# A change to a kernel

A Trainium2 kernel in raw Bass. Each change is traced through the code before it is run; then its result is given, and at the end why.

## The inputs

From the reference program:

~~~python
D_MODEL = 1024
BATCH = 1
SEQ = 512
DEPTH = 2
CHUNK = 64
HEAD_DIM = 64
ROPE_THETA = 10000.0
RMS_EPS = 1e-6
A_Q_HEADS = 8
A_KV_HEADS = 2
A_WINDOW = 128
A_WINDOW_CHUNKS = A_WINDOW // CHUNK
B_HEADS = 4
B_LEFT_CHUNKS = 8
REL_CLIP = 128
C_HEADS = 4
C_BLOCK = 128
D_FF = 2816
CONV_WIDTH = 3
A_Q = A_Q_HEADS * HEAD_DIM
A_KV = A_KV_HEADS * HEAD_DIM
B_HD = B_HEADS * HEAD_DIM
C_HD = C_HEADS * HEAD_DIM
IN_SPLITS = [A_Q, A_KV, A_KV, B_HD, B_HD, B_HD, C_HD, C_HD, C_HD, C_HEADS]
N_IN = sum(IN_SPLITS)
N_BRANCH = 3
kernel_name = "hybrid_gated_swa_chunkrel_fox_convglu"
_drawn_inputs = setup_inputs
def setup_inputs(seed: int = 0) -> dict:
    key = jax.random.key(seed)
    ks = jax.random.split(key, 20)
    f32 = jnp.float32
    def nrm(k, shape, scale):
        return jax.random.normal(k, shape, f32) * scale
    L = DEPTH
    return {
        "x": nrm(ks[0], (BATCH, SEQ, D_MODEL), 1.0),
        "norm1_g": 1.0 + nrm(ks[1], (L, D_MODEL), 0.02),
        "w_in": nrm(ks[2], (L, D_MODEL, N_IN), D_MODEL ** -0.5),
        "b_f": 3.0 + nrm(ks[3], (L, C_HEADS), 0.5),
        "sinks": nrm(ks[4], (L, A_Q_HEADS), 0.5),
        "rel_bias": nrm(ks[5], (L, B_HEADS, 2 * REL_CLIP + 1), 0.1),
        "w_gate": nrm(ks[6], (L, D_MODEL, N_BRANCH * D_MODEL), D_MODEL ** -0.5),
        "b_gate": nrm(ks[7], (L, N_BRANCH * D_MODEL), 0.02),
        "w_br_a": nrm(ks[8], (L, A_Q, D_MODEL), A_Q ** -0.5),
        "w_br_b": nrm(ks[9], (L, B_HD, D_MODEL), B_HD ** -0.5),
        "w_br_c": nrm(ks[10], (L, C_HD, D_MODEL), C_HD ** -0.5),
        "w_out": nrm(ks[11], (L, D_MODEL, D_MODEL), D_MODEL ** -0.5),
        "norm2_g": 1.0 + nrm(ks[12], (L, D_MODEL), 0.02),
        "w_up": nrm(ks[13], (L, D_MODEL, 2 * D_FF), D_MODEL ** -0.5),
        "conv_w": nrm(ks[14], (L, CONV_WIDTH, 2 * D_FF), CONV_WIDTH ** -0.5),
        "conv_b": nrm(ks[15], (L, 2 * D_FF), 0.02),
        "w_down": nrm(ks[16], (L, D_FF, D_MODEL), D_FF ** -0.5),
        "final_g": 1.0 + nrm(ks[17], (D_MODEL,), 0.02),
    }
def setup_inputs(seed=0):
    import zlib
    import numpy as np
    out = dict(_drawn_inputs(seed))
    spreads = {}
    factors = {'norm1_g': 5.404,
     'sinks': 8.0,
     'rel_bias': 6.722,
     'b_gate': 8.0,
     'norm2_g': 2.786,
     'final_g': 2.873}
    for name, (base, spread) in spreads.items():
        noise = np.random.default_rng([zlib.crc32(name.encode()), seed]).standard_normal(out[name].shape)
        drawn = base * np.exp(spread * noise) if base else spread * noise
        out[name] = __import__('jax').numpy.asarray(drawn.astype(out[name].dtype))
    for name, factor in factors.items():
        out[name] = (out[name] * factor).astype(out[name].dtype)
    return out
~~~

## The kernel

This version passes the check below. Parts that the changes do not touch are left out, as marked.

~~~python
from contextlib import ExitStack
import concourse.bass as bass
import numpy as np
from concourse import mybir
F32 = mybir.dt.float32
F32R = mybir.dt.float32r
ACT = mybir.ActivationFunctionType
ALU = mybir.AluOpType
P = 128
L = 2
S = 512
D = 1024
C = D // P
T = S // P
HD = 64
Q_SCALE = HD ** -0.5
EPS = 1e-6
A_PAIRS, B_PAIRS, C_PAIRS = 4, 2, 2
PAIRS = A_PAIRS + B_PAIRS + C_PAIRS
REL_CLIP = 128
# ... lines 21 to 28 stand in the diff
RAW = 4
SPL = 2
SLOT = 8 * P
# ... lines 32 to 35 left out
MIX = WIN + GATES + WOUT
NMIX = len(MIX)
NUP = 2 * FF
NDOWN = 2 * 2 * C
UNITS = NMIX + NUP + NDOWN
PROJ_K = (A_PAIRS, B_PAIRS, C_PAIRS)
PROJ_K0 = (0, A_PAIRS, A_PAIRS + B_PAIRS)
Q_WIN = {0: 0, 1: 1, 2: 2, 3: 3, 6: 4, 7: 5, 12: 6, 13: 7}
# ... lines 44 to 60 left out
NPROB = TURN + 1
# ... lines 62 to 67 left out
def steps_per_unit():
    last_a = NA + PV
    done = [0 if u < 6 else min(last_a, round(last_a * (u - 6) / 13)) for u in range(20)]
    done += [last_a + min(NSTEP - NA, round((NSTEP - NA) * (u - 19) / 24)) for u in range(20, NMIX)]
    first = [0] + done[:-1]
# ... lines 73 to 89 left out
NBANK = 4
# ... lines 91 to 101 left out
        for part in range(2):
# ... lines 103 to 107 left out
    return np.concatenate([parts[n] for n in CONST_AT], 1).astype(np.float32)
# ... lines 109 to 137 left out
    def __init__(self, sem, per_layer, head=0):
        self.sem, self.per_layer, self.head = sem, per_layer, head
    def at(self, layer, n):
        return layer * self.per_layer + (n + 1 + self.head)
def build(nc, A):
    with ExitStack() as ctx:
        def sb(name, shape, dt=F32):
            return ctx.enter_context(nc.sbuf_tensor(name, shape, dt))
        def ps(name):
            return ctx.enter_context(nc.psum_tensor(name, [P, S], F32))
        def sem(name):
            return ctx.enter_context(nc.semaphore(name))
# ... lines 150 to 153 left out
        act2 = sb("act2", [P, HALVES[0], 2, S], F32R)
# ... lines 155 to 157 left out
        raw = sb("raw", [P, RAW, SLOT])
        whi = sb("whi", [P, SPL, SLOT], F32R)
        wlo = sb("wlo", [P, SPL, SLOT], F32R)
        rt = sb("rt", [P, S])
        tab = sb("tab", [P, 2, S])
        fq = sb("fq", [P, 4, S], F32R)
        fk = sb("fk", [P, S], F32R)
        rel = sb("rel", [P, 4, S])
        prob = [sb(f"prob{i}", [P, S]) for i in range(NPROB)]
        probT = sb("probT", [P, 2, TURNED])
        v_odd = sb("v_odd", [P, CHUNKS // 2 - 1, P])
        tmp = [sb(f"tmp{i}", [P, S]) for i in range(2)]
        consts = sb("consts", [P, CONST_COLS])
        def const(name):
            at, n = CONST_AT[name]
            return consts[:, at:at + n]
# ... lines 174 to 180 stand in the diff
        gate_b = sb("gate_b", [P, 3 * C])
        wf = sb("wf", [P, C, 4])
        wf_g = sb("wf_g", [P, C, 4])
        blank = sb("blank", [P, 2 * P], F32R)
        stat = sb("stat", [P, 2, T])
        mx = sb("mx", [P, 8])
        nmx = sb("nmx", [P, 8])
        sums = sb("sums", [P, 8])
        sink_e = sb("sink_e", [P, 8])
        rsum = sb("rsum", [P, 8])
# ... lines 191 to 203 stand in the diff
        acc = [q[:, m, :] for m in range(6)] + [k[:, 0, :], v[:, 0].rearrange("p t d -> p (t d)")]
        MERGED_AT = [0, 1, 2, 3, 4, 5, 8, 9]
        def pair(x):
            return x.rearrange("p (i n) -> p i n", i=2)
        ka_st = act2[:, PAIRS:PAIRS + 2]
# ... lines 209 to 222 left out
        bank = [ps(f"dense{i}") for i in range(NBANK)]
        bank_s = [ps("scores0"), ps("scores1")]
        bank_t = ps("turned")
        bank_y = ps("branch")
        bank_r = [bank_s[0], bank_s[1], bank_t, bank_y]
        raw_in = [sem(f"raw_in{i}") for i in range(RAW)]
# ... lines 229 to 243 left out
        w_lo = signal("w_lo", UNITS, RAW)
        used = signal("used", UNITS, SPL)
        group = signal("group", 12)
        h_mid = signal("h_mid", C)
        h_new = signal("h_new", 2 * C, C)
# ... lines 249 to 251 left out
        ssum_done = signal("ssum_done", 2 * C, C)
# ... lines 253 to 297 left out
        hp = signal("hp", 2 * FF)
# ... lines 299 to 303 left out
        silu = signal("silu", FF)
        glu = signal("glu", FF)
        glu_hi = signal("glu_hi", FF)
        glu_lo = signal("glu_lo", FF, 2)
        f_blank = sem("f_blank")
# ... lines 309 to 326 stand in the diff
        def wait_alone(eng, name, sem_, value):
            eng.wait_ge(sem_, value)
            eng.sem_inc(past_wait[name], 1)
        def gain(row, m):
            return gains[:, dsl(row * C + m, 1)]
# ... lines 332 to 340 left out
        for n_, u_ in enumerate(MIX):
            for kind_, c_, g_ in AHEAD[n_]:
                freed[g_] = (v_done, c_) if kind_ == "v" else freed[g_ - NBANK]
            for i_, g_ in enumerate(INSIDE[n_]):
# ... lines 345 to 351 left out
                else:
                    freed[g_] = (h_new, u_[1])
        block = ctx.enter_context(nc.Block())
# ... lines 355 to 367 stand in the diff
            def load_x(c):
                sp.dma_start(h[:, c, :], A["x"][:, c, :]).then_inc(x_in_s[c], 16)
            load_x(1)
            load_x(3)
            sp.dma_start(raw[:, 0, SLOT // 2:SLOT], A["w_in"][0, 0, :, SLOT // 2:SLOT]).then_inc(raw_in[0], 16)
# ... lines 373 to 383 left out
            def load_second():
                for i in range(2):
                    cols = slice(i * (SLOT // 2), (i + 1) * (SLOT // 2))
# ... lines 387 to 391 left out
            def load_next_first(l):
                sp.wait_ge(w_lo.sem, w_lo.at(l, UNITS - RAW))
                sp.dma_start(raw[:, 0, :], A["w_in"][l + 1, 0]).then_inc(raw_in[0], 16)
            def load_up(l, f, s, chunk):
                back = RAW if not isinstance(f, int) or f >= 2 else 2
                wait_alone(sp, "sp", w_lo.sem, w_lo.at(l, NMIX + f - back))
                sp.dma_start(raw[:, s, :], A["w_up"][l, dsl(chunk, 1)].rearrange("u p n -> p (u n)")).then_inc(raw_in[s], 16)
            def load_up_pair(l, half, j, jj):
                f = UP0[half] + 2 * j
                for i in range(2):
# ... lines 402 to 408 stand in the diff
                    sp.dma_start(raw[:, s, 0:cols], A[f"w_down{half}"][l, 2 * m + part]).then_inc(raw_in[s], 16)
            def load_layer_head(l):
                sp.wait_ge(scores.sem, scores.at(l, -1))
                sp.dma_start(tab[:, :, :], A["rotary"]).then_inc(tab_in, 16)
                sp.wait_ge(wf_s.sem, wf_s.at(l, -1))
                sp.dma_start(wf[:, :, :], A["w_f"][l]).then_inc(wf_in, 16)
                sp.wait_ge(gate_t.sem, gate_t.at(l, -1))
                sp.dma_start(small[:, :], A["small"][l]).then_inc(small_in, 16)
            def place_forget(l):
                sp.wait_ge(f_lo.sem, f_lo.at(l, 0))
                sp.wait_ge(f_blank, 1)
                for i in range(2):
                    for f in range(4):
                        row = F_ROW[f] + i
                        sp.dma_start(fq[row:row + 1, f, :].bitcast(F32), f_part[i][f:f + 1, :].bitcast(F32)).then_inc(f_rows, 16)
                    for s in range(2):
                        row = F_ROW[s] + 2 + i
                        sp.dma_start(fk[row:row + 33:32, :].bitcast(F32), f_part[i][s:s + 3:2, :].bitcast(F32)).then_inc(f_rows, 16)
# ... lines 427 to 441 stand in the diff
                        load_second()
                    elif n > 0:
                        load_mixer(l, n)
                    if l == 0 and n == 2:
                        sp.dma_start(consts[:, :], A["consts"]).then_inc(const_in, 16)
# ... lines 447 to 452 left out
                for half in range(2):
                    for j in range(2):
                        load_up_pair(l, half, j, j)
# ... lines 456 to 473 stand in the diff
            pe.sem_inc(used.sem, used.head)
            pe.sem_inc(turned.sem, turned.head)
# ... lines 476 to 478 left out
            def split_mm(out, col, s, xhi, xlo, start, stop, m=P):
                a, b = whi[:, s, col:col + m], wlo[:, s, col:col + m]
                mm(out, a, xhi, start=start, stop=False)
                mm(out, a, xlo, start=False, stop=False)
                return mm(out, b, xhi, start=False, stop=stop)
# ... lines 484 to 616 left out
            def mixer_unit(l, n):
                u, s = MIX[n], n % SPL
                tiles = mixer_tiles(u)
# ... lines 620 to 626 left out
                done = 0
# ... lines 628 to 663 left out
            def up_pair(l, half, j, jj, first):
                f = UP0[half] + 2 * j
                for i in range(2):
                    pe.wait_ge(w_lo.sem, w_lo.at(l, NMIX + f + i))
                    lead = first and half == 0
                    if not isinstance(j, int) or j >= 2:
                        before = (hp, 2 * (PAIR0[half] + j) + i - NBANK)
                    else:
                        before = (h_mid if half else h_new, C - NBANK + 2 * j + i)
# ... lines 673 to 679 stand in the diff
                        pe.wait_ge(hp.sem, hp.at(l, 2 * (PAIR0[half] + HALVES[half]) - NBANK + m))
                    elif part == 0:
                        done = (h_mid.sem, h_mid.at(l, m - NBANK)) if half == 0 else (h_new.sem, h_new.at(l, C + m - NBANK))
                        pe.wait_ge(*done)
                    for c in range(nk):
                        ch = part * nk + c
                        if m == 0:
                            pe.wait_ge(glu_lo.sem, glu_lo.at(l, PAIR0[half] + ch))
# ... lines 688 to 759 stand in the diff
            for l in range(L):
                for n in range(NMIX):
# ... lines 762 to 765 left out
                for half in range(2):
                    for j in range(2):
                        up_pair(l, half, j, j, j == 0)
# ... lines 769 to 778 stand in the diff
            act.sem_inc(p_t.sem, p_t.head)
            act.sem_inc(gate_t.sem, gate_t.head)
            def split_hi(l, n, s, r, arrived, cols):
                act.wait_ge(raw_in[r], arrived)
                act.wait_ge(used.sem, used.at(l, n - SPL))
                fn(whi[:, s, 0:cols], raw[:, r, 0:cols], ACT.Copy).then_inc(w_hi.sem, 1)
            def split_hi_mixer(l, n):
                split_hi(l, n, n % SPL, raw_slot(n), raw_value(l, n), unit_cols(MIX[n]))
            def split_hi_ffn(l, f, r, cols):
                split_hi(l, NMIX + f, r % SPL, r, raw_value_ffn(l, f, r), cols)
# ... lines 789 to 791 left out
            def square(m, ready, free_sq):
                act.wait_ge(h_new.sem, ready)
                if free_sq is not None:
                    act.wait_ge(ssum_done.sem, free_sq)
                fn(sq[m % 2][:, :], h[:, m, :], ACT.Square).then_inc(sq_done.sem, 1)
# ... lines 797 to 816 left out
            def first_square(c):
                if c >= 2:
                    act.wait_ge(ssum_done.sem, c - 1)
                to = ssum if c == 0 else sq[c % 2]
# ... lines 821 to 842 left out
            def split_qk_hi(l, item):
                kind, c, s, to = item
# ... lines 845 to 857 left out
            def step_exp_a(l, i):
# ... lines 859 to 862 left out
                for s in range(2):
                    last = fn(prob[i % NPROB][:, s * P:s * P + w], bank_s[i % 2][:, s * P:s * P + w], ACT.Exp,
                              bias=nmx[:, r + s:r + s + 1], accum_out=sums[:, r + s:r + s + 1])
                act.wait_ge(s_sink.sem, s_sink.at(l, i))
                fn(sink_e[:, r:r + 2], sink_e[:, r:r + 2], ACT.Exp).then_inc(s_exp.sem, 1)
            def step_exp(l, i):
# ... lines 869 to 873 left out
                fn(prob[i % NPROB][:, 0:w], prob[i % NPROB][:, 0:w], ACT.Exp, bias=nmx[:, r:r + 1],
                   accum_out=sums[:, r:r + 1]).then_inc(s_exp.sem, 1)
# ... lines 876 to 901 left out
            def rotate(l, n):
# ... lines 903 to 906 left out
                scale = Q_SCALE if n in Q_WIN else 1.0
# ... lines 908 to 931 left out
            def conv_tap2(l, i, jj, pair):
                act.wait_ge(hp.sem, hp.at(l, 2 * pair + i))
                act.wait_ge(glu_lo.sem, glu_lo.at(l, pair - 2))
                fn(cv[i][jj], hpad[i][jj][:, 2:HP], ACT.Identity, scale=cpar(l, i * FF + pair, 2),
                   bias=cpar(l, i * FF + pair, 3)).then_inc(tap2.sem, 1)
            def up_pair(l, half, j, jj, before):
# ... lines 938 to 943 left out
                if before:
                    gated(l, half, j - 1, 1 - jj)
            def gated(l, half, j, jj):
                pair = PAIR0[half] + j
                conv_tap2(l, 1, jj, pair)
                act.wait_ge(tap0.sem, tap0.at(l, 2 * pair))
# ... lines 950 to 978 stand in the diff
                        split_hi_ffn(l, 0, 0, SLOT)
                    elif (l, n) == (0, 0):
                        act.wait_ge(second_in, 16)
                        fn(whi[:, 1, 0:SLOT // 2], raw[:, 1, 0:SLOT // 2], ACT.Copy).then_inc(second_hi, 1)
                        act.wait_ge(raw_in[1], 16)
                        fn(whi[:, 1, SLOT // 2:SLOT], raw[:, 1, SLOT // 2:SLOT], ACT.Copy).then_inc(w_hi.sem, 1)
# ... lines 985 to 1016 left out
                for half in range(2):
# ... lines 1018 to 1022 left out
                        root(l, 1)
                    up_pair(l, half, 1, 1, True)
# ... lines 1025 to 1079 stand in the diff
            dve.sem_inc(w_lo.sem, w_lo.head)
            dve.sem_inc(s_max.sem, s_max.head)
# ... lines 1082 to 1085 left out
            dve.sem_inc(glu_lo.sem, glu_lo.head)
# ... lines 1087 to 1105 left out
            def split_lo_mixer(l, n):
                split_lo(l, n, n % SPL, raw_slot(n), unit_cols(MIX[n]))
            def split_lo_ffn(l, f, r, cols):
                split_lo(l, NMIX + f, r % SPL, r, cols)
# ... lines 1110 to 1144 left out
            def split_qk_lo(l, n, item):
                kind, c, s, to = item
# ... lines 1147 to 1257 left out
            def after(l, n):
# ... lines 1259 to 1264 left out
                if u[0] == "win":
                    i = u[1]
                    if i in ROPE:
                        scale = Q_SCALE if i in Q_WIN else 1.0
# ... lines 1269 to 1317 left out
            def hp_evac(l, half, i, j, jj):
                dve.wait_ge(used.sem, used.at(l, NMIX + UP0[half] + 2 * j + i))
                ve.tensor_tensor(hpad[i][jj][:, 2:HP], bank[2 * jj + i][:, :], rt[:, :], ALU.mult).then_inc(hp.sem, 1)
            def taps(l, half, i, j, jj):
                pair = PAIR0[half] + j
                e = 2 * pair + i
                dve.wait_ge(tap2.sem, tap2.at(l, e))
                ve.scalar_tensor_tensor(out=cv[i][jj], in0=hpad[i][jj][:, 1:HP - 1], scalar=cpar(l, i * FF + pair, 1),
                                        in1=cv[i][jj], op0=ALU.mult, op1=ALU.add).then_inc(tap1.sem, 1)
                dve.wait_ge(tap1.sem, tap1.at(l, e))
                ve.scalar_tensor_tensor(out=cv[i][jj], in0=hpad[i][jj][:, 0:S], scalar=cpar(l, i * FF + pair, 0),
                                        in1=cv[i][jj], op0=ALU.mult, op1=ALU.add).then_inc(tap0.sem, 1)
            def gated(l, half, j, jj):
                pair = PAIR0[half] + j
                taps(l, half, 1, j, jj)
                dve.wait_ge(tanh.sem, tanh.at(l, pair))
                ve.scalar_tensor_tensor(out=th[jj], in0=th[jj], scalar=1.0, in1=cv[0][jj],
                                        op0=ALU.add, op1=ALU.mult).then_inc(silu.sem, 1)
                dve.wait_ge(silu.sem, silu.at(l, pair))
                dve.wait_ge(tap0.sem, tap0.at(l, 2 * pair + 1))
                ve.scalar_tensor_tensor(out=th[jj], in0=th[jj], scalar=0.5, in1=cv[1][jj],
                                        op0=ALU.mult, op1=ALU.mult).then_inc(glu.sem, 1)
            def gated_lo(l, half, j, jj):
                pair = PAIR0[half] + j
                dve.wait_ge(glu_hi.sem, glu_hi.at(l, pair))
# ... lines 1343 to 1349 stand in the diff
                                 ALU.add).then_inc(h_new.sem if half else h_mid.sem, 1)
            def up_pair(l, half, j, jj, before, before2):
# ... lines 1352 to 1366 left out
                if before:
                    gated(l, half, j - 1, 1 - jj)
                if before or half == 1:
                    hp_evac(l, half, 0, j, jj)
# ... lines 1371 to 1399 stand in the diff
            for l in range(L):
                for n in range(NMIX):
                    if n + 1 == NMIX:
                        split_lo_ffn(l, 0, 0, SLOT)
                    elif (l, n) == (0, 0):
                        dve.wait_ge(second_hi, 1)
                        ve.tensor_tensor(wlo[:, 1, 0:SLOT // 2], raw[:, 1, 0:SLOT // 2],
                                         whi[:, 1, 0:SLOT // 2].bitcast(F32), ALU.subtract).then_inc(second_lo, 1)
# ... lines 1408 to 1458 left out
                for half in range(2):
                    last = HALVES[half] - 1
                    up_pair(l, half, 0, 0, False, False)
                    up_pair(l, half, 1, 1, True, False)
# ... lines 1463 to 1473 stand in the diff
                            gated_lo(l, half, last - 1, 0)
                            taps(l, half, 0, last, 1)
                            hp_evac(l, half, 1, last, 1)
                        if u == 1:
                            gated(l, half, last, 1)
                        if u == 2:
                            gated_lo(l, half, last, 1)
# ... lines 1481 to 1512 stand in the diff
                if m == 0:
                    wait_alone(pool, "pool", sq_done.sem, ready)
                    nc.gpsimd.tensor_copy(ssum[:, :], sq[0][:, :]).then_inc(ssum_done.sem, 1)
                else:
                    pool.wait_ge(sq_done.sem, ready)
                    pool.wait_ge(ssum_done.sem, own)
                    nc.gpsimd.tensor_tensor(ssum[:, :], ssum[:, :], sq[m % 2][:, :], ALU.add).then_inc(ssum_done.sem, 1)
            zeros = k[:, 4, 0:2 * P]
            nc.gpsimd.memset(zeros, 0.0).then_inc(wf_zero, 1)
            pool.wait_ge(wf_zero, 1)
# ... lines 1523 to 1536 stand in the diff
    a = {name: np.ascontiguousarray(x) for name, x in inputs.items()}
    def chunks(x):
        x = x.reshape(*x.shape[:-1], -1, P)
        return np.moveaxis(x, -1, 0)
    norms = np.stack([a["norm1_g"], a["norm2_g"]], 1).reshape(2 * L, D)
# ... lines 1542 to 1550 left out
    def tiles(w, cols):
        w = w.reshape(L, w.shape[1] // P, P, w.shape[2] // cols, cols)
        return w.transpose(0, 3, 2, 1, 4).reshape(L, w.shape[3], P, -1)
    heads = [h * HD + i for p in range(A_PAIRS) for h in (p, p + A_PAIRS) for i in range(HD)]
    w_in = np.concatenate([a["w_in"][:, :, heads], a["w_in"][:, :, len(heads):18 * P]], 2)
    w_f = a["w_in"][:, :, 18 * P:18 * P + 4].reshape(L, C, P, 4).swapaxes(1, 2)
# ... lines 1557 to 1572 stand in the diff
    }
    nc = bacc.Bacc("TRN2", target_bir_lowering=False, num_devices=1, dynamic_dma_scratch_size=1024)
    aps = {}
# ... lines 1576 to 1582 stand in the diff
~~~

## The check

Each version is built for the chip and then run in the instruction-level simulator with its race detector on. The run must end, and the outputs must be finite and agree with the reference within bounds. A version can fail by a data race, a semaphore race, a deadlock, NaN or inf, wrong values, a read of memory that it has not written, or a refusal by the build. The simulator fills memory that was never written with NaN and refuses most reads of bytes that still belong to an earlier tile.

## Change 1, to the kernel above

~~~diff
--- before.py
+++ after.py
@@ -21,8 +21,6 @@
 D_FF = 2816
 FF = D_FF // P
 HALVES = (12, 10)
-LAST_GROUPS = HALVES[1] // 2
-LAST_UNITS = 2 * LAST_GROUPS
 NEG = -1e30
 LOWEST = -3e38
 WARM = 19
@@ -174,7 +172,7 @@
         ident, mean = const("ident"), const("mean")
         mask_b, mask_c = const("mask_b"), const("mask_c")
         frow, own_half, eps = const("frow"), const("own_half"), const("eps")
-        first = sb("first", [P, SLOT // 2 + 2 * L * C])
+        first = sb("first", [P, SLOT // 2 + (2 * L + 1) * C])
         gains = first[:, SLOT // 2:]
         conv = sb("conv", [P, L * 2 * FF * 4])
         small = sb("small", [P, 3 * C + 9])
@@ -191,13 +189,10 @@
         nsink = sb("nsink", [P, 4])
         hi_f = hg[:, 0].bitcast(F32)
         x_in = q[:, :, :].rearrange("p c s -> p (c s)").rearrange("p (t d) -> p t d", t=T)
-        out_st = x_in
+        y_out = q
         sq = [probT[:, i, 0:S] for i in range(2)]
         ssum = prob[2]
         f_lin, f_aux, f_min, f_cum = prob[0], prob[1], prob[2], probT[:, 0, 0:S]
-        y_sum = [[prob[t][:, :] for t in range(T)], [rel[:, t, :] for t in range(T)]]
-        y_gained = [out_st[:, t, 0:S] for t in range(T)]
-        gain_row, junk = tab[:, :, :].rearrange("p i s -> p (i s)"), tmp[0][:, :]
         rot, vt = tmp, tmp[1]
         q_st = [act2[:, p] for p in range(PAIRS)]
         f_part = [act2[0:4, PAIRS - 1, i, :] for i in range(2)]
@@ -309,18 +304,17 @@
         f_rows = sem("f_rows")
         wf_zero = sem("wf_zero")
         fin_mm = sem("fin_mm")
-        fin_tr = sem("fin_tr")
-        fin_res = sem("fin_res")
-        fin_sum = sem("fin_sum")
+        fin_h = sem("fin_h")
         fin_sq = sem("fin_sq")
-        fin_left = sem("fin_left")
-        fin_bias = sem("fin_bias")
-        fin_yg = sem("fin_yg")
+        fin_add = sem("fin_add")
+        fin_ms = sem("fin_ms")
         fin_root = sem("fin_root")
         fin_rec = sem("fin_rec")
-        gain_row_in = sem("gain_row_in")
+        fin_rt = sem("fin_rt")
+        fin_copy = sem("fin_copy")
+        fin_g = sem("fin_g")
         o_fin_v = sem("o_fin_v")
-        o_fin_a = sem("o_fin_a")
+        o_fin_p = sem("o_fin_p")
         stored = sem("stored")
         dsl = bass.ds
         past_wait = {e: sem(f"past_wait_{e}") for e in ("sp", "dve", "pool")}
@@ -355,13 +349,16 @@
         UP0 = (0, 2 * HALVES[0] + 2 * C)
         DOWN0 = (2 * HALVES[0], 2 * FF + 2 * C)
         PAIR0 = (0, HALVES[0])
-        def down_order(half):
+        def down_order(half, last=False):
             u = 0
-            for m4 in range(0, C, 4):
+            for block_of in (range(0, 4), range(4, C - 1), range(C - 1, C)) if last else (range(0, 4), range(4, C)):
                 for part in range(2):
-                    for m in range(m4, m4 + 4):
+                    for m in block_of:
                         yield u, m, part
                         u += 1
+        NDOWN_LAST = 2 * (C - 1)
+        bank_f = [[bank_y, bank_s[1]], [bank[0], bank[1]]]
+        SIDES = [slice(0, 2 * P), slice(2 * P, S)]
         @block.sync
         def _(sp):
             sp.dma_start(first[:, :], A["first"]).then_inc(half_in, 16)
@@ -402,7 +399,7 @@
                     load_up(l, f + i, (2 * jj + i) % RAW, i * FF + PAIR0[half] + j)
             def load_down(l, half):
                 cols = HALVES[half] // 2 * P
-                for u, m, part in down_order(half):
+                for u, m, part in down_order(half, (l, half) == (L - 1, 1)):
                     f = DOWN0[half] + u
                     s = f % RAW
                     sp.wait_ge(w_lo.sem, w_lo.at(l, NMIX + f - RAW))
@@ -427,15 +424,6 @@
             def load_rel(l):
                 sp.wait_ge(s_neg.sem, s_neg.at(l, -1))
                 sp.dma_start(rel[:, :, :], A["rel"][l]).then_inc(relrow_in, 16)
-            def load_down_last(l):
-                for u in range(LAST_UNITS):
-                    f = DOWN0[1] + u
-                    s = f % RAW
-                    sp.wait_ge(w_lo.sem, w_lo.at(l, NMIX + f - RAW))
-                    sp.dma_start(raw[:, s, :], A["w_down_last"][u]).then_inc(raw_in[s], 16)
-                    if u == RAW:
-                        sp.wait_ge(used.sem, used.at(l, NMIX + DOWN0[1] - 1))
-                        sp.dma_start(gain_row, A["gain_row"]).then_inc(gain_row_in, 16)
             for l in range(L):
                 for n in range(NMIX):
                     if (l, n) == (0, 1):
@@ -456,18 +444,18 @@
                     with sp.Fori(1, HALVES[half] // 2) as it:
                         for jj in range(2):
                             load_up_pair(l, half, it * 2 + jj, jj)
-                    if (l, half) == (L - 1, 1):
-                        load_down_last(l)
-                    else:
-                        load_down(l, half)
+                    load_down(l, half)
                 if l + 1 < L:
                     load_next_first(l)
-            for t in range(T):
-                for half in range(1 if t == T - 1 else 0, 2):
-                    sp.wait_ge(o_fin_v if half else o_fin_a, t + 1)
-                    sp.dma_start(A["out"][0, t * P:(t + 1) * P, half * S:(half + 1) * S],
-                                 out_st[:, t, half * S:(half + 1) * S]).then_inc(stored, 16)
-            sp.wait_ge(stored, 2 * T * 16)
+            def store(signal_, count, m0, m1, side):
+                sp.wait_ge(signal_, count)
+                sp.dma_start(A["out"][m0:m1, :, SIDES[side]].rearrange("c p s -> p c s"),
+                             y_out[:, m0:m1, SIDES[side]]).then_inc(stored, 16)
+            store(o_fin_v, 1, 5, C, 0)
+            store(o_fin_p, 1, 0, 5, 0)
+            store(o_fin_v, 2, 0, 3, 1)
+            store(o_fin_v, 3, 3, 6, 1)
+            sp.wait_ge(stored, 5 * 16)
         @block.tensor
         def _(pe):
             mm = nc.tensor.matmul
@@ -673,7 +661,10 @@
                     up_unit(l, i, before, 2 * jj + i, first=lead and i == 0)
             def down(l, half):
                 nk = HALVES[half] // 2
-                for u, m, part in down_order(half):
+                last_half = (l, half) == (L - 1, 1)
+                for u, m, part in down_order(half, last_half):
+                    if last_half and m == C - 1:
+                        continue
                     f = DOWN0[half] + u
                     pe.wait_ge(w_lo.sem, w_lo.at(l, NMIX + f))
                     if part == 0 and m < NBANK:
@@ -688,72 +679,38 @@
                         last = split_mm(bank[m % 4][:, :], c * P, f % SPL, act2[:, ch, 0, :], act2[:, ch, 1, :],
                                         part == 0 and c == 0, part == 1 and c == nk - 1)
                     last.then_inc(used.sem, 1)
-            def turn_residual(t, dh):
-                if dh == 1:
-                    pe.wait_ge(fin_res, t + 1)
-                for c in range(4):
-                    last = nc.tensor.transpose(bank_r[t][:, c * P:(c + 1) * P],
-                                               h[:, 4 * dh + c, t * P:(t + 1) * P], ident[:, :])
-                last.then_inc(fin_tr, 1)
-            def down_last(l):
-                def tile(dh, g, t, last_g):
-                    s = (DOWN0[1] + dh * LAST_GROUPS + g) % SPL
-                    for c in range(2):
-                        ch = 2 * g + c
-                        if dh == 0 and t == 0:
-                            pe.wait_ge(glu_lo.sem, glu_lo.at(l, PAIR0[1] + ch))
-                        a, b = whi[:, s, c * S:(c + 1) * S], wlo[:, s, c * S:(c + 1) * S]
-                        a_hi, a_lo = act2[:, ch, 0, t * P:(t + 1) * P], act2[:, ch, 1, t * P:(t + 1) * P]
-                        mm(bank[t][:, :], a_hi, a, start=ch == 0, stop=False)
-                        mm(bank[t][:, :], a_hi, b, start=False, stop=False)
-                        last = mm(bank[t][:, :], a_lo, a, start=False, stop=last_g and c == 1)
-                    return last
-                def half_tile(dh, g, t, side):
-                    s = (DOWN0[1] + dh * LAST_GROUPS + g) % SPL
-                    to = bank_r[0][:, 0:2 * P] if side else bank[t][:, 0:2 * P]
-                    for c in range(2):
-                        ch, at = 2 * g + c, c * S + side * 2 * P
-                        a, b = whi[:, s, at:at + 2 * P], wlo[:, s, at:at + 2 * P]
-                        a_hi, a_lo = act2[:, ch, 0, t * P:(t + 1) * P], act2[:, ch, 1, t * P:(t + 1) * P]
-                        mm(to, a_hi, a, start=side == 1 and c == 0, stop=False)
-                        mm(to, a_hi, b, start=False, stop=False)
-                        last = mm(to, a_lo, a, start=False, stop=c == 1)
-                    return last
-                for u in range(LAST_GROUPS):
-                    pe.wait_ge(w_lo.sem, w_lo.at(l, NMIX + DOWN0[1] + u))
-                    for t in range(T):
-                        if u == 0:
-                            pe.wait_ge(hp.sem, hp.at(l, 2 * FF - NBANK + t))
-                        last = tile(0, u, t, u == LAST_GROUPS - 1)
-                        if u == LAST_GROUPS - 1 and t < T - 1:
-                            last.then_inc(fin_mm, 1)
-                    last.then_inc(used.sem, 1)
-                    if u == 1:
-                        pe.wait_ge(h_mid.sem, h_mid.at(l, C - 1))
-                        for t in range(T):
-                            turn_residual(t, 0)
-                for u in range(LAST_GROUPS - 2):
-                    pe.wait_ge(w_lo.sem, w_lo.at(l, NMIX + DOWN0[1] + LAST_GROUPS + u))
-                    for t in range(T):
-                        if u == 0:
-                            pe.wait_ge(fin_sum, t + 1)
-                        last = tile(1, u, t, False)
-                    last.then_inc(used.sem, 1)
-                    if u == 1:
-                        for t in range(T):
-                            turn_residual(t, 1)
-                pe.wait_ge(w_lo.sem, w_lo.at(l, NMIX + DOWN0[1] + 2 * LAST_GROUPS - 2))
-                for t in range(2):
-                    tile(1, LAST_GROUPS - 2, t, False)
-                pe.wait_ge(w_lo.sem, w_lo.at(l, NMIX + DOWN0[1] + 2 * LAST_GROUPS - 1))
-                for t in range(T):
-                    if t >= 2:
-                        tile(1, LAST_GROUPS - 2, t, False)
-                    if t < T - 1:
-                        tile(1, LAST_GROUPS - 1, t, True).then_inc(fin_mm, 1)
-                pe.wait_ge(fin_res, T + 1)
+            def token_means(side):
+                pe.wait_ge(fin_add, side + 1)
+                for t in (2 * side, 2 * side + 1):
+                    last = mm(bank_t[:, t:t + 1], ssum[:, t * P:(t + 1) * P], mean[:, 0:1], start=True, stop=True)
+                last.then_inc(fin_ms, 1)
+            def spread_factors(side):
+                pe.wait_ge(fin_rec, side + 1)
+                for to in bank_f[side]:
+                    for i in range(2):
+                        t = 2 * side + i
+                        last = nc.tensor.transpose(to[:, i * P:(i + 1) * P], stat[:, 1, t:t + 1].to_broadcast([P, P]),
+                                                   ident[:, :])
+                    last.then_inc(fin_rt, 1)
+            def down_last_chunk(l):
+                nk = HALVES[1] // 2
+                pe.wait_ge(h_new.sem, h_new.at(l, C + C - 1 - NBANK))
                 for side in range(2):
-                    half_tile(1, LAST_GROUPS - 1, T - 1, side).then_inc(fin_mm, 1)
+                    to = bank_r[0][:, 0:2 * P] if side else bank[(C - 1) % NBANK][:, 0:2 * P]
+                    for part in range(2):
+                        f = DOWN0[1] + NDOWN_LAST + part
+                        if side == 0:
+                            pe.wait_ge(w_lo.sem, w_lo.at(l, NMIX + f))
+                        for c in range(nk):
+                            ch = part * nk + c
+                            last = split_mm(to, c * P, f % SPL, act2[:, ch, 0, SIDES[side]], act2[:, ch, 1, SIDES[side]],
+                                            part == 0 and c == 0, part == 1 and c == nk - 1)
+                            if (side, part, c) == (1, 1, 1):
+                                token_means(0)
+                    last.then_inc(fin_mm, 1)
+                spread_factors(0)
+                token_means(1)
+                spread_factors(1)
             pe.wait_ge(wf_zero, 2)
             for _ in range(WARM):
                 mm(bank_t[0:32, 0:2 * P], blank[:, 0:32], blank[:, :], start=True, stop=True)
@@ -769,10 +726,9 @@
                     with pe.Fori(1, HALVES[half] // 2) as it:
                         for jj in range(2):
                             up_pair(l, half, it * 2 + jj, jj, False)
+                    down(l, half)
                     if (l, half) == (L - 1, 1):
-                        down_last(l)
-                    else:
-                        down(l, half)
+                        down_last_chunk(l)
         @block.scalar
         def _(act):
             fn = nc.scalar.activation
@@ -950,29 +906,10 @@
                 fn(th[jj], cv[0][jj], ACT.Tanh, scale=0.5).then_inc(tanh.sem, 1)
                 act.wait_ge(glu.sem, glu.at(l, pair))
                 fn(act2[:, dsl(j, 1), 0, :].rearrange("p c s -> p (c s)"), th[jj], ACT.Copy).then_inc(glu_hi.sem, 1)
-            def down_last(l, last):
-                for u in range(LAST_UNITS):
-                    f = DOWN0[1] + u
-                    split_hi_ffn(l, f, f % RAW, SLOT)
-                    if u == 0:
-                        conv_tap2(l, 0, 1, PAIR0[1] + last)
-                    if u == 1:
-                        gated(l, 1, last, 1)
-                    if u == 2:
-                        fn(stat[:, 1, 0:1], eps, ACT.Sqrt)
-                    if u in (3, LAST_GROUPS + 2):
-                        dh = u // LAST_GROUPS
-                        if dh == 0:
-                            act.wait_ge(used.sem, used.at(l, NMIX + DOWN0[1] - 1))
-                        for t in range(T):
-                            act.wait_ge(fin_tr, dh * T + t + 1)
-                            fn(y_sum[dh][t], bank_r[t][:, :], ACT.Copy).then_inc(fin_res, 1)
-                    if u == LAST_GROUPS + 1:
-                        for t in range(T):
-                            act.wait_ge(fin_sum, t + 1)
-                            if t > 0:
-                                act.wait_ge(fin_sq, t)
-                            fn(junk, y_sum[0][t], ACT.Square, accum_out=mx[:, t:t + 1]).then_inc(fin_sq, 1)
+            def final_chunk(l, m):
+                act.wait_ge(h_new.sem, h_new.at(l, C + m))
+                fn(y_out[:, m, :], h[:, m, :], ACT.Copy, scale=gain(2 * L, m)).then_inc(fin_g, 1)
+                square(m, h_new.at(l, C + m), ssum_done.at(l, C + m - 2) if m >= 2 else None)
             for l in range(L):
                 for n in range(NMIX):
                     if n + 1 == NMIX:
@@ -1025,55 +962,43 @@
                     with act.Fori(1, HALVES[half] // 2) as it:
                         for jj in range(2):
                             up_pair(l, half, it * 2 + jj, jj, True)
-                    if (l, half) == (L - 1, 1):
-                        down_last(l, last)
-                        continue
                     cols = HALVES[half] // 2 * P
                     done = [None, None]
-                    for u, m, part in down_order(half):
+                    last_half = (l, half) == (L - 1, 1)
+                    for u, m, part in down_order(half, last_half):
                         f = DOWN0[half] + u
                         split_hi_ffn(l, f, f % RAW, cols)
+                        if last_half and u == 2:
+                            fn(stat[:, 1, 0:1], eps, ACT.Sqrt)
                         if u == 0:
                             conv_tap2(l, 0, 1, PAIR0[half] + last)
                         if u == 1:
                             gated(l, half, last, 1)
-                        if half == 1 and done[0] is not None:
+                        if last_half and done[0] is not None:
+                            final_chunk(l, done[0])
+                        elif half == 1 and done[0] is not None:
                             norm_chunk(l, 1, done[0])
                         done = [done[1], m if part == 1 else None]
-                    if half == 1:
-                        if l + 1 < L:
-                            split_hi_mixer(l + 1, 0)
+                    if half == 1 and not last_half:
+                        split_hi_mixer(l + 1, 0)
                         norm_chunk(l, 1, C - 2)
                         norm_chunk(l, 1, C - 1)
-            def final_out(t):
-                act.wait_ge(fin_rec, t + 1)
-                fn(out_st[:, t, 0:S], y_gained[t], ACT.Copy, scale=stat[:, 1, t:t + 1]).then_inc(o_fin_a, 1)
-            act.wait_ge(fin_bias, 1)
-            act.wait_ge(fin_yg, T)
-            for t in range(T - 1):
-                act.wait_ge(fin_sum, T + t + 1)
-                fn(junk, y_sum[1][t], ACT.Square, accum_out=nmx[:, t:t + 1]).then_inc(fin_sq, 1)
-                act.wait_ge(fin_sq, T + t + 1)
-                fn(stat[:, 0, t:t + 1], nmx[:, t:t + 1], ACT.Sqrt, scale=1.0 / D,
-                   bias=sums[:, t:t + 1]).then_inc(fin_root, 1)
-                if t > 0:
-                    final_out(t - 1)
-            t = T - 1
-            act.wait_ge(fin_sum, 2 * T)
-            fn(junk[:, 0:2 * P], y_sum[1][t][:, 0:2 * P], ACT.Square, accum_out=mx[:, T:T + 1]).then_inc(fin_sq, 1)
-            act.wait_ge(fin_sq, 2 * T)
-            fn(mx[:, T + 1:T + 2], mx[:, T:T + 1], ACT.Identity, scale=1.0 / D,
-               bias=sums[:, t:t + 1]).then_inc(fin_left, 1)
-            final_out(t - 1)
-            act.wait_ge(fin_sum, 2 * T + 1)
-            fn(junk[:, 2 * P:S], y_sum[1][t][:, 2 * P:S], ACT.Square, accum_out=nmx[:, t:t + 1]).then_inc(fin_sq, 1)
-            act.wait_ge(fin_left, 1)
-            act.wait_ge(fin_sq, 2 * T + 1)
-            fn(stat[:, 0, t:t + 1], nmx[:, t:t + 1], ACT.Sqrt, scale=1.0 / D,
-               bias=mx[:, T + 1:T + 2]).then_inc(fin_root, 1)
-            final_out(t)
-            act.wait_ge(o_fin_a, T)
-            act.dma_start(A["out"][0, t * P:(t + 1) * P, 0:S], out_st[:, t, 0:S]).then_inc(stored, 16)
+            for side in range(2):
+                cols = SIDES[side]
+                act.wait_ge(fin_h, side + 1)
+                act.wait_ge(ssum_done.sem, ssum_done.at(L - 1, 2 * C - 3))
+                fn(sq[(C - 1) % 2][:, cols], h[:, C - 1, cols], ACT.Square).then_inc(fin_sq, 1)
+                fn(y_out[:, C - 1, cols], h[:, C - 1, cols], ACT.Copy, scale=gain(2 * L, C - 1)).then_inc(fin_g, 1)
+                act.wait_ge(fin_ms, side + 1)
+                fn(stat[:, 0, 2 * side:2 * side + 2], bank_t[:, 2 * side:2 * side + 2], ACT.Sqrt,
+                   bias=eps).then_inc(fin_root, 1)
+                if side == 0:
+                    act.wait_ge(fin_rt, 2)
+                    fn(rt[:, cols], bank_f[0][1][:, 0:2 * P], ACT.Copy).then_inc(fin_copy, 1)
+            act.wait_ge(fin_rt, 4)
+            fn(rt[:, cols], bank_f[1][1][:, 0:2 * P], ACT.Copy).then_inc(fin_copy, 1)
+            act.wait_ge(o_fin_p, 2)
+            act.dma_start(A["out"][6:C, :, cols].rearrange("c p s -> p c s"), y_out[:, 6:C, cols]).then_inc(stored, 16)
         @block.vector
         def _(dve):
             ve = nc.vector
@@ -1343,7 +1268,7 @@
                 to = act2[:, dsl(j, 1), :, :].rearrange("p c i s -> p (c i) s")
                 ve.tensor_tensor(to[:, 1, :], th[jj], to[:, 0, :].bitcast(F32), ALU.subtract).then_inc(glu_lo.sem, 1)
             def down_evac(l, half, u, m):
-                if half == 1 and m > 0:
+                if half == 1 and m > 0 and l + 1 < L:
                     norm_lo(l, C + m - 1, m - 1, 2 * l + 2)
                 dve.wait_ge(used.sem, used.at(l, NMIX + DOWN0[half] + u))
                 ve.tensor_tensor(h[:, m, :], h[:, m, :], bank[m % NBANK][:, :],
@@ -1371,29 +1296,6 @@
                 else:
                     reciprocal_rms(l, 1)
                     ve.memset(pads[:, :, 0:2], 0.0).then_inc(pad0.sem, 1)
-            def down_last(l, last):
-                for u in range(LAST_UNITS):
-                    f = DOWN0[1] + u
-                    split_lo_ffn(l, f, f % RAW, SLOT)
-                    if u == 0:
-                        gated_lo(l, 1, last - 1, 0)
-                        taps(l, 1, 0, last, 1)
-                        hp_evac(l, 1, 1, last, 1)
-                    if u == 1:
-                        gated(l, 1, last, 1)
-                    if u == 2:
-                        gated_lo(l, 1, last, 1)
-                    if u == LAST_GROUPS:
-                        for t in range(T):
-                            if t < T - 1:
-                                dve.wait_ge(fin_mm, t + 1)
-                            else:
-                                dve.wait_ge(used.sem, used.at(l, NMIX + f - 1))
-                            dve.wait_ge(fin_res, t + 1)
-                            ve.tensor_tensor(y_sum[0][t], y_sum[0][t], bank[t][:, :],
-                                             ALU.add).then_inc(fin_sum, 1)
-                dve.wait_ge(fin_sq, T)
-                ve.tensor_scalar(sums[:, 0:T], mx[:, 0:T], 1.0 / D, eps, ALU.mult, ALU.add).then_inc(fin_bias, 1)
             def halve_gate_bias(l):
                 dve.wait_ge(small_in, 16 * l + 16)
                 ve.tensor_scalar(gate_b[:, :], small[:, 0:3 * C], 0.5, None, ALU.mult).then_inc(half_b.sem, 1)
@@ -1463,11 +1365,9 @@
                     with dve.Fori(1, HALVES[half] // 2) as it:
                         for jj in range(2):
                             up_pair(l, half, it * 2 + jj, jj, True, True)
-                    if (l, half) == (L - 1, 1):
-                        down_last(l, last)
-                        continue
                     done = None
-                    for u, m, part in down_order(half):
+                    last_half = (l, half) == (L - 1, 1)
+                    for u, m, part in down_order(half, last_half):
                         f = DOWN0[half] + u
                         split_lo_ffn(l, f, f % RAW, HALVES[half] // 2 * P)
                         if u == 0:
@@ -1481,32 +1381,35 @@
                         if done is not None:
                             down_evac(l, half, u - 1, done)
                         done = m if part == 1 else None
-                    if half == 1:
-                        if l + 1 < L:
-                            split_lo_mixer(l + 1, 0)
+                    if half == 1 and not last_half:
+                        split_lo_mixer(l + 1, 0)
                         down_evac(l, half, 2 * C - 1, C - 1)
                         norm_lo(l, 2 * C - 1, C - 1, 2 * l + 2)
-            def final_out(t):
-                dve.wait_ge(fin_root, t + 1)
-                ve.reciprocal(stat[:, 1, t:t + 1], stat[:, 0, t:t + 1]).then_inc(fin_rec, 1)
-                dve.wait_ge(fin_rec, t + 1)
-                ve.scalar_tensor_tensor(out=out_st[:, t, S:2 * S], in0=y_sum[1][t], scalar=stat[:, 1, t:t + 1],
-                                        in1=gain_row[:, S:2 * S], op0=ALU.mult, op1=ALU.mult).then_inc(o_fin_v, 1)
-            for t in range(T - 1):
-                dve.wait_ge(fin_mm, T - 1 + t + 1)
-                dve.wait_ge(fin_res, T + t + 1)
-                ve.tensor_tensor(y_sum[1][t], y_sum[1][t], bank[t][:, :], ALU.add).then_inc(fin_sum, 1)
-                if t > 0:
-                    final_out(t - 1)
-            dve.wait_ge(fin_res, 2 * T)
-            for side in range(2):
-                dve.wait_ge(fin_mm, 2 * T - 1 + side)
-                to = y_sum[1][T - 1][:, 2 * P:S] if side else y_sum[1][T - 1]
-                ve.tensor_tensor(to, to, bank_r[0][:, 0:2 * P] if side else bank[T - 1][:, :],
-                                 ALU.add).then_inc(fin_sum, 1)
-                if side == 0:
-                    final_out(T - 2)
-            final_out(T - 1)
+            def last_chunk(side):
+                cols = SIDES[side]
+                dve.wait_ge(fin_mm, side + 1)
+                ve.tensor_tensor(h[:, C - 1, cols], h[:, C - 1, cols],
+                                 bank_r[0][:, 0:2 * P] if side else bank[(C - 1) % NBANK][:, 0:2 * P],
+                                 ALU.add).then_inc(fin_h, 1)
+                dve.wait_ge(fin_sq, side + 1)
+                dve.wait_ge(ssum_done.sem, ssum_done.at(L - 1, 2 * C - 2))
+                ve.tensor_tensor(ssum[:, cols], ssum[:, cols], sq[(C - 1) % 2][:, cols], ALU.add).then_inc(fin_add, 1)
+            def token_factors(side):
+                dve.wait_ge(fin_root, side + 1)
+                ve.reciprocal(stat[:, 1, 2 * side:2 * side + 2], stat[:, 0, 2 * side:2 * side + 2]).then_inc(fin_rec, 1)
+            def final_out(side, m0, m1):
+                dve.wait_ge(fin_rt, 2 * side + 1)
+                dve.wait_ge(fin_g, C + side)
+                part = y_out[:, m0:m1, SIDES[side]]
+                ve.tensor_tensor(part, part, bank_f[side][0][:, 0:2 * P].unsqueeze(1).to_broadcast([P, m1 - m0, 2 * P]),
+                                 ALU.mult).then_inc(o_fin_v, 1)
+            last_chunk(0)
+            token_factors(0)
+            last_chunk(1)
+            final_out(0, 5, C)
+            token_factors(1)
+            final_out(1, 0, 3)
+            final_out(1, 3, 6)
         @block.gpsimd
         def _(pool):
             def add_square(m, ready, own):
@@ -1523,14 +1426,15 @@
             nc.gpsimd.tensor_copy(blank[:, :], zeros).then_inc(wf_zero, 1)
             for l in range(L):
                 for e in range(2):
-                    if (l, e) == (L - 1, 1):
-                        continue
-                    for m in range(C):
+                    for m in range(C - 1 if (l, e) == (L - 1, 1) else C):
                         add_square(m, sq_done.at(l, e * C + m), ssum_done.at(l, e * C + m - 1))
-            pool.wait_ge(gain_row_in, 16)
-            for t in range(T):
-                pool.wait_ge(fin_sum, t + 1)
-                nc.gpsimd.tensor_tensor(y_gained[t], y_sum[0][t], gain_row[:, 0:S], ALU.mult).then_inc(fin_yg, 1)
+            for side, chunks_ in ((0, range(0, 5)), (1, range(6, C))):
+                pool.wait_ge(fin_copy, side + 1)
+                pool.wait_ge(fin_g, C + side)
+                for m in chunks_:
+                    part = y_out[:, m, SIDES[side]]
+                    last = nc.gpsimd.tensor_tensor(part, part, rt[:, SIDES[side]], ALU.mult)
+                last.then_inc(o_fin_p, 1)
 def kernel(**inputs):
     import concourse.bacc as bacc
     from concourse.bass_utils import run_bass_kernel_spmd
@@ -1557,16 +1461,14 @@
     down = tiles(a["w_down"], P).reshape(L, C, P, FF, P)
     halves = [down[:, :, :, 0:HALVES[0]], down[:, :, :, HALVES[0]:]]
     downs = [d.reshape(L, C, P, 2, -1).swapaxes(2, 3).reshape(L, 2 * C, P, -1) for d in halves]
-    last = a["w_down"][L - 1, HALVES[0] * P:].reshape(LAST_GROUPS, 2, P, 2, S)
-    last = last.transpose(3, 0, 2, 1, 4).reshape(LAST_UNITS, P, 2 * S)
     arrays = {
         "x": chunks(a["x"][0]).swapaxes(1, 2),
         "w_in": tiles(w_in, P), "w_f": w_f, "w_gate": tiles(a["w_gate"], P),
         "w_br_a": tiles(a["w_br_a"][:, heads], 2 * P), "w_br_b": tiles(a["w_br_b"], 2 * P),
         "w_br_c": tiles(a["w_br_c"], 2 * P), "w_out": tiles(a["w_out"], P), "w_up": tiles(a["w_up"], P),
-        "w_down0": downs[0], "w_down1": downs[1], "w_down_last": last,
-        "first": np.concatenate([tiles(w_in, P)[0, 0, :, 0:SLOT // 2], chunks(norms).reshape(P, -1)], 1),
-        "gain_row": np.broadcast_to(a["final_g"], (P, D)),
+        "w_down0": downs[0], "w_down1": downs[1],
+        "first": np.concatenate([tiles(w_in, P)[0, 0, :, 0:SLOT // 2], chunks(norms).reshape(P, -1),
+                                 chunks(a["final_g"])], 1),
         "conv": conv, "small": small,
         "rel": np.moveaxis(a["rel_bias"][:, :, distance], 1, 2),
         "consts": const_array(), "rotary": rotary_table(),
@@ -1576,7 +1478,7 @@
     for name, x in arrays.items():
         arrays[name] = np.ascontiguousarray(x)
         aps[name] = nc.dram_tensor(f"in_{name}", x.shape, F32, kind="ExternalInput").ap()
-    aps["out"] = nc.dram_tensor("out_0", (1, S, D), F32, kind="ExternalOutput").ap()
+    aps["out"] = nc.dram_tensor("out_0", (C, P, S), F32, kind="ExternalOutput").ap()
     build(nc, aps)
     r = run_bass_kernel_spmd(nc, [{f"in_{n}": x for n, x in arrays.items()}], core_ids=[0])
-    return r.results[0]["out_0"]
+    return np.ascontiguousarray(r.results[0]["out_0"].reshape(1, D, S).swapaxes(1, 2))
~~~

### Trace

1. Hunks in order.
 - LAST_GROUPS and LAST_UNITS go.
 - `first` grows by 8 columns. `y_out = q` replaces `out_st`, and the names y_sum, y_gained, gain_row and junk go.
 - Semaphores: eight removed, seven added (fin_h, fin_add, fin_ms, fin_rt, fin_copy, fin_g, o_fin_p).
 - `down_order` gains a last form. NDOWN_LAST, bank_f and SIDES are new.
 - SP: load_down runs for every half, followed by four stores.
 - PE: `down` skips m=7 in the last half. token_means, spread_factors and down_last_chunk are new.
 - ACT: final_chunk and the two-side tail. DVE: last_chunk, token_factors, final_out. Pool: seven squares, then y_out multiplied by rt.
 - Host: final_g goes into `first`, and the output is (C, P, S), transposed at the end.

2. Unit order. With last=True the blocks are 0..3, 4..6 and 7. Units 0..3 are m0..3 part 0 and 4..7 are part 1; 8..10 are m4..6 part 0 and 11..13 part 1; 14 and 15 are m7. NDOWN_LAST = 14 agrees. DOWN0[1] = 44+16 = 60, so m7 is f = 74 and 75, in whi slots 0 and 1. SP, PE, ACT and DVE all pass the same flag. Closed.

3. Are `used` increments missing for units 14 and 15? `split_hi` waits `used.at(l, n - SPL)`, so unit 15 waits for unit 13, which PE counts. DVE evacuates m6 at u=14, waiting for unit 13. At u=15 `done` is None, and after the loop it holds 7, unused because of `not last_half`. Nothing waits for 14 or 15.

4. ACT's delayed list. done[0] is m0 at u=6, m1 at 7, m2 at 8, m3 at 9, m4 at 13, m5 at 14 and m6 at 15. That gives seven final_chunk calls, so fin_g = 7 and sq_done stops at C+6. Pool's `range(C - 1 ...)` makes seven adds. The tail raises fin_g to 8, then 9, and the consumers wait `C + side` = 8, 9. Counts agree.

5. Can the pipeline cycle in the last half? final_chunk(0), in ACT's unit 6, waits h_new C+0, which DVE gives after split_lo of unit 5, whose high half ACT has already issued. final_chunk(4) at u=13 needs DVE's u=12. final_chunk(6) at u=15 needs DVE's u=14, and so w_hi of 14 and used of 13. PE's unit 13 needs only w_lo 13. m4 on PE waits h_new C+0, m6 waits C+2. No cycle.

6. The split last chunk. `pe.wait_ge(h_new.sem, h_new.at(l, C + C - 1 - NBANK))` is m3, the previous owner of bank[3]. Side 0 goes to bank[3][:, 0:256], side 1 to bank_s[0][:, 0:256]. Each has one start at (part 0, c 0) and one stop at (part 1, c 4). Side 1 rereads whi and wlo for both units; no later unit overwrites them. DVE reads bank[3] after fin_mm 1 while PE writes bank_s[0], a different bank.

7. token_means(0) sits inside side 1's open group. Does its start=True clear that group's bits? The Trainium skill's PSUM page limits the clear to the bank written; this one is bank_t while the group is in bank_s[0]. The second column's start in bank_t clears only bits, and the first column's data stays. The product is ssum[128 features, 128 tokens].T @ mean[:, 0:1], one value per token on partitions. Both operands are fp32 SBUF, legal. The definition of `mean` is in left-out lines.

8. bank_t between ACT's read of columns 0:2 and PE's write of columns 2:4: is it a bank collision? ACT's Sqrt increments fin_root, DVE's reciprocal waits it and increments fin_rec, and `spread_factors(0)` waits fin_rec before `token_means(1)` is issued. ACT's read is therefore complete. Closed.

9. spread_factors. The input is stat[p] broadcast over 128 columns; its transpose gives out[m, n] = stat[n], the token's factor on every partition, columns i*P for t = 2*side + i. Banks: bank_y (DVE reads) and bank_s[1] (ACT reads), then bank[0] and bank[1]. The last users of bank[0] and bank[1] are m4 and m5, evacuated on DVE before the reciprocal whose fin_rec PE waits for. fin_rt becomes 1, 2, 3, 4. DVE waits 1 and 3; ACT waits 2 and 4. Each reader has its own bank, so no two engines share one.

10. Tail deadlock walk.
 - PE fin_mm 1; DVE fin_h 1; ACT Square, fin_sq 1, fin_g 8.
 - DVE fin_add 1; PE token_means(0), fin_ms 1; ACT fin_root 1; DVE fin_rec 1.
 - PE finishes side 1 (fin_mm 2), then fin_rt 2. ACT copies rt, then waits fin_h 2, which DVE gives from fin_mm 2. ACT gives fin_sq 2, DVE fin_add 2, PE fin_ms 2, ACT fin_root 2.
 - DVE's final_out(0) needs fin_rt 1 and fin_g 8, both present. Then fin_rec 2, fin_rt 4.
 - Pool needs fin_copy 1 and 2 and fin_g 8 and 9. It ends.

11. sq and ssum. ACT overwrites sq[1] for m7 after `ssum_done.at(L - 1, 2 * C - 3)`, the add of m5, which was sq[1]'s last reader; m6 used sq[0]. DVE's add into ssum waits 2C-2, Pool's add of m6. Side 1 writes ssum[:, 256:512], and PE's side-0 read is of columns 0:256: disjoint.

12. y_out over q: could a reader of q or a tile aliased onto it still be live at ACT's first write? The write waits h_new C+0, which follows DVE's gated_lo at u=2 and the PE units that consumed the activations. The mixer's uses of q precede this layer's h_mid. Lines that place cv, th and hpad are left out, but their last readers also precede that evacuation. Closed by the order on DVE and the h_new wait.

13. rt: its last reader is hp_evac at DVE u=0; ACT's write follows fin_rt 2, which depends on DVE's fin_rec. Pool reads rt after fin_copy. The stat preload write at u=2 precedes ACT's own fin_root, and so DVE's reciprocal into the same column. `Sqrt` with `bias=eps` has no 1/D, which needs `mean` to carry it; its name and its pairing with ssum fit.

14. Output split. Side 0: DVE chunks 5..7, Pool 0..4. Side 1: DVE 0..2 and 3..5, Pool 6..7. Every chunk is multiplied once. ACT's side-1 write to chunk 7 is columns 256:512, DVE's side-0 range ends at column 256. Stores cover the same five rectangles: four on SP, one on ACT, total 5*16 = 80. Pool increments only on its last instruction; each Q7 core works in order by the GPSIMD page, and completion needs all eight, so the earlier ones are done.

15. Operands. DVE's final_out has one SBUF and one PSUM input, shapes [P, 3, 256]. Pool touches SBUF only. Gains: row 4 gives columns 32..39 of 40. The host adds 32+8 columns to 512, matching. `first` grows by 32 bytes. The output (C, P, S) reshaped to (1, D, S) with axes swapped gives (1, S, D).

16. Weighing. No fault was found. The riskiest new access is PE's second write to bank_t beside ACT's read of it; `pe.wait_ge(fin_rec, side + 1)` closes it. Remaining doubt lies in left-out definitions (`mean`, the aliases of q) and in how the builder takes the stride-0 transpose operand. The forecast is a pass.

Verdict before the run: it passes the check (chance of passing: 87 in 100).

### Result

The version passed the check. It also gave the right result on a Trainium2 chip.

## Why change 1 passed

A near version failed with a data race:

~~~text
PsumBankConflict: PSUM bank conflict (core 0): DVE READ(branch) and the earlier Activation READ(branch) both use PSUM bank 7, partitions 0-31, and nothing orders them: the earlier instruction is Activation instruction #1004 and engine DVE is only synchronized with Activation instructions through #1003.
Prior Instruction I-9750 : ACT Activation wait:S[fin_rt]>=2 out=[dt.float32@rt_set+256:[[512, 128], [1, 256]]] in=[dt.float32@branch_set+256:[[512, 128], [1, 256]], 0, 1, 0] func=ActivationFunctionType.Copy  update:S[fin_copy]++1
[cut]
~~~

From that version to this one:

~~~diff
--- before.py
+++ after.py
@@ -358,4 +358,5 @@
                         u += 1
         NDOWN_LAST = 2 * (C - 1)
+        bank_f = [[bank_y, bank_s[1]], [bank[0], bank[1]]]
         SIDES = [slice(0, 2 * P), slice(2 * P, S)]
         @block.sync
@@ -686,8 +687,10 @@
             def spread_factors(side):
                 pe.wait_ge(fin_rec, side + 1)
-                for t in (2 * side, 2 * side + 1):
-                    last = nc.tensor.transpose(bank_y[:, t * P:(t + 1) * P], stat[:, 1, t:t + 1].to_broadcast([P, P]),
-                                               ident[:, :])
-                last.then_inc(fin_rt, 1)
+                for to in bank_f[side]:
+                    for i in range(2):
+                        t = 2 * side + i
+                        last = nc.tensor.transpose(to[:, i * P:(i + 1) * P], stat[:, 1, t:t + 1].to_broadcast([P, P]),
+                                                   ident[:, :])
+                    last.then_inc(fin_rt, 1)
             def down_last_chunk(l):
                 nk = HALVES[1] // 2
@@ -991,8 +994,8 @@
                    bias=eps).then_inc(fin_root, 1)
                 if side == 0:
-                    act.wait_ge(fin_rt, 1)
-                    fn(rt[:, cols], bank_y[:, cols], ACT.Copy).then_inc(fin_copy, 1)
-            act.wait_ge(fin_rt, 2)
-            fn(rt[:, cols], bank_y[:, cols], ACT.Copy).then_inc(fin_copy, 1)
+                    act.wait_ge(fin_rt, 2)
+                    fn(rt[:, cols], bank_f[0][1][:, 0:2 * P], ACT.Copy).then_inc(fin_copy, 1)
+            act.wait_ge(fin_rt, 4)
+            fn(rt[:, cols], bank_f[1][1][:, 0:2 * P], ACT.Copy).then_inc(fin_copy, 1)
             act.wait_ge(o_fin_p, 2)
             act.dma_start(A["out"][6:C, :, cols].rearrange("c p s -> p c s"), y_out[:, 6:C, cols]).then_inc(stored, 16)
@@ -1396,8 +1399,8 @@
                 ve.reciprocal(stat[:, 1, 2 * side:2 * side + 2], stat[:, 0, 2 * side:2 * side + 2]).then_inc(fin_rec, 1)
             def final_out(side, m0, m1):
-                dve.wait_ge(fin_rt, side + 1)
+                dve.wait_ge(fin_rt, 2 * side + 1)
                 dve.wait_ge(fin_g, C + side)
                 part = y_out[:, m0:m1, SIDES[side]]
-                ve.tensor_tensor(part, part, bank_y[:, SIDES[side]].unsqueeze(1).to_broadcast([P, m1 - m0, 2 * P]),
+                ve.tensor_tensor(part, part, bank_f[side][0][:, 0:2 * P].unsqueeze(1).to_broadcast([P, m1 - m0, 2 * P]),
                                  ALU.mult).then_inc(o_fin_v, 1)
             last_chunk(0)
~~~

The easiest place to break is the spreading of the token factors. DVE multiplies by them from PSUM, while ACT copies them into `rt` for Pool, which has no access to PSUM.

The near version put both readers in `bank_y`. For side 1 both waited for `fin_rt` 2. DVE also waited for `fin_g` 9, but ACT gives that before its second copy, so nothing ordered one read against the other. The message names ACT's copy from `branch_set+256` into `rt_set+256`, and a DVE read of `branch`, bank 7. That DVE instruction is cut; it is likely `final_out(1, 0, 3)`. Side 0 was ordered there: DVE's `last_chunk(1)` waits for `fin_sq` 2, which ACT gives after its first copy.

Here `bank_f = [[bank_y, bank_s[1]], [bank[0], bank[1]]]` gives each reader its own bank. PE transposes the factors twice per side and increments `fin_rt` after each bank. DVE waits for `2 * side + 1` and ACT for 2 and 4, so each starts after its own copy is complete.

The deciding rule is that two engines may not read one PSUM bank in the same partitions without an order. It comes from the message. The Trainium skill's PSUM page agrees and reports wrong data from ScalarE and VectorE reads that collide on trn2. The near version on a chip: not run.

The trace in hindsight. The forecast was right. Step 9 decided it: it gives DVE `bank_y` and `bank[0]`, ACT `bank_s[1]` and `bank[1]`, with `fin_rt` at 1, 2, 3, 4. Step 16 ranks `bank_t` as the riskiest access, while the near version broke at the pair closed in step 9. Steps 7 and 13 left the scale of `mean` to unprinted lines, step 12 the places of `cv`, `th` and `hpad`, and step 16 the stride-0 transpose operand. The passing check and the right result on the chip settle `mean` and the operand; they show no harm from the aliases of `q`.

To carry over. When a change makes two engines read one result from PSUM, check that their reads are in separate banks or ordered. A shared wait on the producer orders neither reader against the other.
